# Two macaron layers with gated convolution and differential attention

A Trainium2 kernel in Tile, and a series of changes to it. Each change is traced through the code, then its result is given.

The kernel keeps the residual `x` in SBUF with features on partitions and runs two layers of `ffn`, `mixer`, `ffn`. Each weight chunk is loaded by DMA and split into a high and a low F32R part, and `mm3` adds three TensorE products per block in PSUM. `Prep` scales and splits `x` and sums its squares, so that the RMS factor is applied after the products. In `mixer`, ScalarE, VectorE and GpSimd run the 31 convolution taps, while TensorE computes the score and value products of the differential attention. Pool tags with fixed slot counts and the tracked reads and writes of each tile order the engines, and the pools of `ffn` and `mixer` use the same bytes in turn.

## The reference

~~~python
import math
import jax, jax.numpy as jnp
from jax import lax
import numpy as np
D_MODEL = 1024
BATCH = 1
SEQ = 512
DEPTH = 2
MIX_WIDTH = D_MODEL
CONV_CH = MIX_WIDTH // 2
CONV_GROUPS = 8
CONV_K = 31
DIFF_WIDTH = MIX_WIDTH - CONV_CH
HEAD_DIM = 64
N_DIFF_HEADS = DIFF_WIDTH // (2 * HEAD_DIM)
D_FF = 2816
NUM_BUCKETS = 32
MAX_DISTANCE = 128
BLOCK_Q = 128
EPS = 1e-6
IN_COLS = 2 * CONV_CH + 3 * DIFF_WIDTH
kernel_name = "hybrid_conformer_conv_diffattn_macaron"
def rms_norm(x, g):
    xf = x.astype(jnp.float32)
    y = xf * lax.rsqrt(jnp.mean(xf * xf, axis=-1, keepdims=True) + EPS)
    return (y * g.astype(jnp.float32)).astype(x.dtype)
def swiglu(h, w_gate, w_up, w_down):
    return (jax.nn.silu(h @ w_gate) * (h @ w_up)) @ w_down
def lambda_init_fn(layer_idx):
    return 0.8 - 0.6 * math.exp(-0.3 * layer_idx)
def rel_bucket(n):
    max_exact = NUM_BUCKETS // 2
    nf = jnp.maximum(n, 1).astype(jnp.float32)
    large = max_exact + (jnp.log(nf / max_exact) / math.log(MAX_DISTANCE / max_exact)
                         * (NUM_BUCKETS - max_exact)).astype(jnp.int32)
    large = jnp.minimum(large, NUM_BUCKETS - 1)
    return jnp.where(n < max_exact, n, large)
def conv_module(a, g, conv_w, conv_b, conv_norm):
    u = a * jax.nn.sigmoid(g)
    rhs = conv_w[:, None, :].astype(u.dtype)
    y = lax.conv_general_dilated(u, rhs, window_strides=(1,), padding=[(CONV_K - 1, 0)],
                                 dimension_numbers=("NWC", "WIO", "NWC"),
                                 feature_group_count=CONV_CH)
    y = y + conv_b
    return jax.nn.silu(rms_norm(y, conv_norm))
def diff_attention(q, k, v, rel_bias, lam, lam_init, subln_g):
    B, H, _, S, d = q.shape
    nb = S // BLOCK_Q
    scale = 1.0 / math.sqrt(d)
    qb = q.reshape(B, H, 2, nb, BLOCK_Q, d).transpose(3, 0, 1, 2, 4, 5)
    k_pos = jnp.arange(S, dtype=jnp.int32)
    bias_tab = rel_bias.astype(jnp.float32)
    def block(args):
        qi, i = args
        q_pos = i * BLOCK_Q + jnp.arange(BLOCK_Q, dtype=jnp.int32)
        dist = q_pos[:, None] - k_pos[None, :]
        bias = bias_tab[rel_bucket(jnp.maximum(dist, 0))].transpose(2, 0, 1)
        s = jnp.einsum("bhmqd,bhmkd->bhmqk", qi, k).astype(jnp.float32) * scale
        s = s + bias[None, :, None]
        s = jnp.where((dist >= 0)[None, None, None], s, -1e30)
        p = jax.nn.softmax(s, axis=-1)
        a = p[:, :, 0] - lam * p[:, :, 1]
        return jnp.einsum("bhqk,bhkd->bhqd", a.astype(v.dtype), v)
    o = lax.map(block, (qb, jnp.arange(nb, dtype=jnp.int32)))
    o = o.transpose(1, 0, 3, 2, 4).reshape(B, S, H, 2 * d)
    o = rms_norm(o, subln_g) * (1.0 - lam_init)
    return o.reshape(B, S, H * 2 * d)
def setup_inputs(seed: int = 0) -> dict:
    key = jax.random.key(seed)
    ks = jax.random.split(key, 24)
    f32 = jnp.float32
    def nrm(k, shape, scale):
        return jax.random.normal(k, shape, f32) * scale
    def gain(k, shape):
        return 1.0 + 0.02 * jax.random.normal(k, shape, f32)
    L = DEPTH
    return {
        "x": jax.random.normal(ks[0], (BATCH, SEQ, D_MODEL), f32),
        "rel_bias": nrm(ks[1], (NUM_BUCKETS, N_DIFF_HEADS), 0.5),
        "ffn1_norm": gain(ks[2], (L, D_MODEL)),
        "ffn1_w_gate": nrm(ks[3], (L, D_MODEL, D_FF), D_MODEL ** -0.5),
        "ffn1_w_up": nrm(ks[4], (L, D_MODEL, D_FF), D_MODEL ** -0.5),
        "ffn1_w_down": nrm(ks[5], (L, D_FF, D_MODEL), D_FF ** -0.5),
        "mix_norm": gain(ks[6], (L, D_MODEL)),
        "w_in": nrm(ks[7], (L, D_MODEL, IN_COLS), D_MODEL ** -0.5),
        "conv_w": nrm(ks[8], (L, CONV_K, CONV_CH), CONV_K ** -0.5),
        "conv_b": nrm(ks[9], (L, CONV_CH), 0.02),
        "conv_norm": gain(ks[10], (L, CONV_CH)),
        "q_norm": gain(ks[11], (L, HEAD_DIM)),
        "k_norm": gain(ks[12], (L, HEAD_DIM)),
        "lambda_q1": nrm(ks[13], (L, HEAD_DIM), 0.1),
        "lambda_k1": nrm(ks[14], (L, HEAD_DIM), 0.1),
        "lambda_q2": nrm(ks[15], (L, HEAD_DIM), 0.1),
        "lambda_k2": nrm(ks[16], (L, HEAD_DIM), 0.1),
        "subln_norm": gain(ks[17], (L, 2 * HEAD_DIM)),
        "w_out": nrm(ks[18], (L, MIX_WIDTH, D_MODEL), MIX_WIDTH ** -0.5),
        "ffn2_norm": gain(ks[19], (L, D_MODEL)),
        "ffn2_w_gate": nrm(ks[20], (L, D_MODEL, D_FF), D_MODEL ** -0.5),
        "ffn2_w_up": nrm(ks[21], (L, D_MODEL, D_FF), D_MODEL ** -0.5),
        "ffn2_w_down": nrm(ks[22], (L, D_FF, D_MODEL), D_FF ** -0.5),
    }
def reference(x, rel_bias, ffn1_norm, ffn1_w_gate, ffn1_w_up, ffn1_w_down, mix_norm, w_in,
              conv_w, conv_b, conv_norm, q_norm, k_norm, lambda_q1, lambda_k1, lambda_q2,
              lambda_k2, subln_norm, w_out, ffn2_norm, ffn2_w_gate, ffn2_w_up, ffn2_w_down):
    B, S, _ = x.shape
    H, d = N_DIFF_HEADS, HEAD_DIM
    splits = np.cumsum([CONV_CH, CONV_CH, DIFF_WIDTH, DIFF_WIDTH]).tolist()
    for l in range(DEPTH):
        x = x + 0.5 * swiglu(rms_norm(x, ffn1_norm[l]), ffn1_w_gate[l], ffn1_w_up[l], ffn1_w_down[l])
        h = rms_norm(x, mix_norm[l])
        a, g, q, k, v = jnp.split(h @ w_in[l], splits, axis=-1)
        conv_out = conv_module(a, g, conv_w[l], conv_b[l], conv_norm[l])
        q = q.reshape(B, S, H, 2, d).transpose(0, 2, 3, 1, 4)
        k = k.reshape(B, S, H, 2, d).transpose(0, 2, 3, 1, 4)
        q = rms_norm(q, q_norm[l])
        k = rms_norm(k, k_norm[l])
        v = v.reshape(B, S, H, 2 * d).transpose(0, 2, 1, 3)
        lam_init = lambda_init_fn(l)
        lam = (jnp.exp(jnp.sum(lambda_q1[l].astype(jnp.float32) * lambda_k1[l].astype(jnp.float32)))
               - jnp.exp(jnp.sum(lambda_q2[l].astype(jnp.float32) * lambda_k2[l].astype(jnp.float32)))
               + lam_init)
        diff_out = diff_attention(q, k, v, rel_bias, lam, lam_init, subln_norm[l])
        x = x + jnp.concatenate([conv_out, diff_out], axis=-1) @ w_out[l]
        x = x + 0.5 * swiglu(rms_norm(x, ffn2_norm[l]), ffn2_w_gate[l], ffn2_w_up[l], ffn2_w_down[l])
    return x
_drawn_inputs = setup_inputs
def setup_inputs(seed=0):
    import zlib
    import numpy as np
    out = dict(_drawn_inputs(seed))
    spreads = {}
    factors = {'ffn1_norm': 4.381,
     'conv_norm': 16.654,
     'q_norm': 5.292,
     'k_norm': 6.567,
     'lambda_q1': 2.735,
     'subln_norm': 15.885,
     'ffn2_norm': 6.408}
    for name, (base, spread) in spreads.items():
        noise = np.random.default_rng([zlib.crc32(name.encode()), seed]).standard_normal(out[name].shape)
        drawn = base * np.exp(spread * noise) if base else spread * noise
        out[name] = __import__('jax').numpy.asarray(drawn.astype(out[name].dtype))
    for name, factor in factors.items():
        out[name] = (out[name] * factor).astype(out[name].dtype)
    return out
~~~

## The kernel

This version passes the check below.

~~~python
import math
from contextlib import ExitStack
import numpy as np
import concourse.bass as bass
import concourse.tile as tile
from concourse import mybir
from concourse._compat import with_exitstack
from concourse.masks import make_identity
F32 = mybir.dt.float32
F32R = mybir.dt.float32r
I32 = mybir.dt.int32
AF = mybir.ActivationFunctionType
ALU = mybir.AluOpType
AX = mybir.AxisListType
P = 128
DEPTH = 2
SEQ = 512
DM = 1024
KT = DM // P
NT = SEQ // P
DFF = 2816
FT = DFF // P
HALF = FT // 2
CC = 512
CT = CC // P
TAPS = 31
PAD = TAPS - 1
HEADS = 4
HD = 64
VD = 2 * HD
NBUCKET = 32
MAXDIST = 128
EPS = 1e-6
MASK = -1e30
RLEN = 640
STATS_AT = 5
SPACE = 344
POOL_TAPS = (TAPS, 0, 0, 10)
_COLS = [
    ("ffn1_norm", KT), ("mix_norm", KT), ("ffn2_norm", KT), ("conv_w", CT * TAPS),
    ("conv_b", CT), ("conv_norm", CT), ("q_norm", 1), ("k_norm", 1), ("subln_norm", 1),
]
_AT, NPAR = {}, 0
for _n, _w in _COLS:
    _AT[_n] = NPAR
    NPAR += _w
def lambda_init(layer):
    return 0.8 - 0.6 * math.exp(-0.3 * layer)
@with_exitstack
def trunk(ctx: ExitStack, tc: tile.TileContext, xt, par, lamv, relb, onehot,
          gu1, dn1, wag, wqkv, wout, gu2, dn2, out):
    nc = tc.nc
    V, S, G, T = nc.vector, nc.scalar, nc.gpsimd, nc.tensor
    const = ctx.enter_context(tc.tile_pool(name="const", bufs=1))
    small = ctx.enter_context(tc.tile_pool(name="small", bufs=2))
    act = ctx.enter_context(tc.tile_pool(name="act", bufs=1))
    wp = ctx.enter_context(tc.tile_pool(name="wp", bufs=1))
    tmp = ctx.enter_context(tc.tile_pool(name="tmp", bufs=2))
    psum = ctx.enter_context(tc.tile_pool(name="psum", bufs=1, space=bass.MemoryType.PSUM))
    dram = ctx.enter_context(tc.tile_pool(name="dram", bufs=1, space=bass.MemoryType.DRAM))
    def f32(ap):
        return ap.bitcast(F32)
    BANKS = {"mm": 2, "sc": 2, "po": 2, "tp": 1, "y": 1}
    def bank(tag, name):
        return psum.tile([P, 512], F32, tag=tag, name=name, bufs=BANKS[tag])
    def chunk(src, eng=None, cuts=1):
        raw = wp.tile([P, 1024], F32, tag="wraw", name="wraw", bufs=4)
        hi = wp.tile([P, 1024], F32R, tag="whi", name="whi", bufs=5)
        lo = wp.tile([P, 1024], F32R, tag="wlo", name="wlo", bufs=5)
        n = 1024 // cuts
        for c in range(cuts):
            s = slice(c * n, (c + 1) * n)
            nc.sync.dma_start(raw[:, s], src[:, s])
            S.activation(hi[:, s], raw[:, s], AF.Copy)
            (eng or V).tensor_tensor(out=lo[:, s], in0=raw[:, s], in1=f32(hi[:, s]), op=ALU.subtract)
        return hi, lo
    def mm3(ps, w, x, start, stop, pin=False):
        (wh, wl), (xh, xl) = w, x
        first = T.matmul(ps, wh, xh, start=start, stop=False)
        if pin:
            tc.keep_in_program_order(first)
        T.matmul(ps, wh, xl, start=False, stop=False)
        T.matmul(ps, wl, xh, start=False, stop=stop)
    x = act.tile([P, KT, SEQ], F32, tag="x", name="x")
    acth = act.tile([P, KT, SEQ], F32R, tag="acth", name="acth")
    actl = act.tile([P, KT, SEQ], F32R, tag="actl", name="actl")
    pars = []
    for l in range(DEPTH):
        pt = const.tile([P, NPAR], F32, tag=f"par{l}", name=f"par{l}")
        pars.append(pt)
    nc.scalar.dma_start(pars[0], par[0])
    nc.sync.dma_start(x[:, 0, :], xt[0])
    lead = [chunk(gu1[0, 0, i], cuts=2) for i in range(2)]
    for k in range(1, KT):
        nc.sync.dma_start(x[:, k, :], xt[k])
    nc.gpsimd.dma_start(pars[1], par[1])
    ident = const.tile([P, P], F32, tag="ident", name="ident")
    make_identity(nc, ident)
    ones = const.tile([P, P], F32, tag="ones", name="ones")
    G.memset(ones, 1.0)
    ones_r = const.tile([P, P + SPACE], F32R, tag="ones_r", name="ones_r")[:, :P]
    V.tensor_scalar(ones_r, ones, 1.0, None, op0=ALU.mult)
    mhalf = const.tile([P, 16], F32, tag="mhalf", name="mhalf")
    G.memset(mhalf, -0.5)
    def col(l, name, i=0):
        c = _AT[name] + i
        return pars[l][:, c : c + 1]
    def rsqrt(v, n, use=""):
        y = small.tile([P, n], F32, tag=f"rs_y{n}{use}", name="rs_y")
        G.tensor_tensor(y, v, mhalf[:, :n], op=ALU.pow)
        return y
    def rows_rstd(s, dim, use="", pin=False):
        ps = bank("y", "ps_rows")
        for j in range(NT):
            mm = T.transpose(ps[:, j * P : (j + 1) * P], s[:, j * P : (j + 1) * P], ident)
            if pin:
                tc.keep_in_program_order(mm)
        v = small.tile([P, NT], F32, tag=f"rowv{use}", name="rowv")
        V.tensor_reduce(v, ps.rearrange("p (j c) -> p j c", j=NT), axis=AX.X, op=ALU.add)
        V.tensor_scalar(v, v, 1.0 / dim, EPS, op0=ALU.mult, op1=ALU.add)
        return rsqrt(v, NT, use)
    def spread(rc, tag, pin=False, split=False):
        parts, dt, left = [rc], F32, ones
        if split:
            hi = small.tile([P, NT], F32R, tag="rc_hi", name="rc_hi")
            V.tensor_scalar(hi, rc, 1.0, None, op0=ALU.mult)
            lo = small.tile([P, NT], F32, tag="rc_lo", name="rc_lo")
            V.tensor_tensor(lo, rc, f32(hi), op=ALU.subtract)
            parts, dt, left = [f32(hi), lo], F32R, ones_r
        ps = bank("y", "ps_spread")
        for n, part in enumerate(parts):
            dg = tmp.tile([P, NT, P], dt, tag=("diag", "sq")[n], name="diag", bufs=1 + n)
            V.tensor_tensor(
                dg, ident.unsqueeze(1).broadcast_to([P, NT, P]),
                part.unsqueeze(2).broadcast_to([P, NT, P]), op=ALU.mult,
            )
            mm = T.matmul(ps, left, dg.rearrange("p j c -> p (j c)"), start=n == 0, stop=n == len(parts) - 1)
            if pin:
                tc.keep_in_program_order(mm)
        r = act.tile([P, SEQ], F32, tag=tag, name=tag)
        S.activation(r, ps, AF.Copy)
        return r
    class Prep:
        def __init__(self, l, gain):
            self.l, self.gain = l, gain
            self.hi, self.lo = acth, actl
            self.s = tmp.tile([P, SEQ], F32, tag="ssum", name="ssum", bufs=1)
        def tile(self, k):
            g = col(self.l, self.gain, k)
            S.activation(self.hi[:, k, :], x[:, k, :], AF.Copy, scale=g)
            V.scalar_tensor_tensor(
                self.lo[:, k, :], x[:, k, :], g, f32(self.hi[:, k, :]), op0=ALU.mult, op1=ALU.subtract
            )
            if k == 0:
                S.activation(self.s, x[:, k, :], AF.Square)
            else:
                sq = tmp.tile([P, SEQ], F32, tag="sq", name="sq")
                S.activation(sq, x[:, k, :], AF.Square)
                G.tensor_tensor(self.s, self.s, sq, op=ALU.add)
        def __getitem__(self, k):
            return self.hi[:, k, :], self.lo[:, k, :]
    def wpart(w, b, n=P):
        return w[0][:, b * n : (b + 1) * n], w[1][:, b * n : (b + 1) * n]
    def products(pr, w, ps, i, pin=False):
        for k in range(KT):
            mm3(ps, wpart(w[i], k), pr[k], k == 0, k == KT - 1, pin=pin and k == 0)
    def first_products(pr, w, ps, early=False):
        if not early:
            rc = rows_rstd(pr.s, DM)
            r = spread(rc, "rb", split=True)
        for k in range(KT):
            if early and k == STATS_AT:
                rc = rows_rstd(pr.s, DM, pin=True)
            for i in range(2):
                mm3(ps[0][i], wpart(w[0][i], k), pr[k], k == 0, k == KT - 1, pin=early and k in (0, STATS_AT))
        for i in range(2):
            for k in range(KT):
                if early and i == 0 and k == STATS_AT:
                    r = spread(rc, "rb", pin=True)
                mm3(ps[1][i], wpart(w[1][i], k), pr[k], k == 0, k == KT - 1, pin=early and k in (0, STATS_AT))
        return rc, r
    def pair_banks(turn):
        tag = ("sc", "po", "mm")[turn % 3]
        return [bank(tag, "ps_pair") for _ in range(2)]
    def ffn(pr, gu, dn, after, lead=None, aside=None):
        with tc.tile_pool(name="ffn", bufs=1) as fp:
            r = None
            for half in range(2):
                hh = fp.tile([P, HALF, SEQ], F32R, tag="hh", name="hh")
                hl = fp.tile([P, HALF, SEQ], F32R, tag="hl", name="hl")
                held = []
                for mm in range(HALF):
                    m = half * HALF + mm
                    if m == 4 and aside:
                        aside(fp)
                    w = lead if lead and m == 0 else [chunk(gu[m, 0]), chunk(gu[m, 1])]
                    held.append((mm, w, pair_banks(m)))
                    if m == 0:
                        continue
                    if m == 1:
                        _, r = first_products(pr, [h[1] for h in held], [h[2] for h in held])
                    else:
                        for i in range(2):
                            products(pr, w, held[-1][2][i], i)
                    for n, _, ps in held:
                        gs = fp.tile([P, SEQ], F32, tag="gs", name="gs", bufs=2)
                        V.tensor_tensor(gs, ps[0], r, op=ALU.mult)
                        sg = fp.tile([P, SEQ], F32, tag="sg", name="sg", bufs=2)
                        S.activation(sg, gs, AF.Silu)
                        us = fp.tile([P, SEQ], F32, tag="us", name="us", bufs=2)
                        V.tensor_tensor(us, ps[1], r, op=ALU.mult)
                        V.tensor_tensor(us, us, sg, op=ALU.mult)
                        S.activation(hh[:, n, :], us, AF.Copy)
                        V.tensor_tensor(hl[:, n, :], us, f32(hh[:, n, :]), op=ALU.subtract)
                    held = []
                w = None
                for m in range(KT):
                    ps = bank("mm", "ps_d")
                    for kk in range(HALF):
                        b = m * HALF + kk
                        if b % 8 == 0:
                            w = chunk(dn[half, b // 8])
                        mm3(ps, wpart(w, b % 8), (hh[:, kk, :], hl[:, kk, :]), kk == 0, kk == HALF - 1)
                    V.scalar_tensor_tensor(x[:, m, :], ps, 0.5, x[:, m, :], op0=ALU.mult, op1=ALU.add)
                    if half == 1:
                        after(m)
    bias = const.tile([P, HEADS, SEQ], F32, tag="bias", name="bias")
    def make_bias(bp):
        ext = small.tile([NBUCKET + 1, HEADS], F32, tag="relb", name="relb", bufs=1)
        V.memset(ext, MASK)
        nc.gpsimd.dma_start(ext[:NBUCKET, :], relb)
        oh = bp.tile([NBUCKET + 1, RLEN], F32, tag="oneh", name="oneh", bufs=1)
        nc.gpsimd.dma_start(oh, onehot)
        row = bp.tile([HEADS, RLEN], F32, tag="brow", name="brow", bufs=1)
        for a, n in ((0, 512), (512, RLEN - 512)):
            ps = bank("tp", "ps_bias")
            T.matmul(ps[:HEADS, :n], ext, oh[:, a : a + n], start=True, stop=True)
            V.tensor_scalar(row[:, a : a + n], ps[:HEADS, :n], -1.0, None, op0=ALU.mult)
        d1 = dram.tile([HEADS, RLEN], F32, tag="d1", name="d1")
        d2 = dram.tile([HEADS, P, RLEN], F32, tag="d2", name="d2")
        nc.gpsimd.dma_start(d1, row)
        nc.gpsimd.dma_start(d2, d1.unsqueeze(1).broadcast_to([HEADS, P, RLEN]))
        skew = bass.AP(d2.tensor, d2.offset + P - 1, [[RLEN - 1, P], [P * RLEN, HEADS], [1, SEQ]])
        nc.gpsimd.dma_start(bias, skew)
    nlam, gq, gsub, ghalf = [], [], [], []
    def make_scalars(bp):
        for l in range(DEPTH):
            lv = bp.tile([P, 4, HD], F32, tag="lamv", name="lamv", bufs=1)
            nc.gpsimd.dma_start(lv, lamv[l].partition_broadcast(P))
            pr = bp.tile([P, 2, HD], F32, tag="lamp", name="lamp", bufs=1)
            V.tensor_tensor(pr[:, 0, :], lv[:, 0, :], lv[:, 1, :], op=ALU.mult)
            V.tensor_tensor(pr[:, 1, :], lv[:, 2, :], lv[:, 3, :], op=ALU.mult)
            d = small.tile([P, 2], F32, tag="lamd", name="lamd", bufs=1)
            V.tensor_reduce(d, pr, axis=AX.X, op=ALU.add)
            e = small.tile([P, 2], F32, tag="lame", name="lame", bufs=1)
            S.activation(e, d, AF.Exp)
            nl = const.tile([P, 1], F32, tag=f"nlam{l}", name=f"nlam{l}")
            V.scalar_tensor_tensor(nl, e[:, 1:2], -lambda_init(l), e[:, 0:1], op0=ALU.add, op1=ALU.subtract)
            nlam.append(nl)
            g = const.tile([P, 2], F32, tag=f"gq{l}", name=f"gq{l}")
            V.memset(g, 0.0)
            for m in range(2):
                d = slice(m * HD, (m + 1) * HD)
                V.scalar_tensor_tensor(
                    g[d, m : m + 1], col(l, "q_norm")[d], -1.0 / math.sqrt(HD), col(l, "k_norm")[d],
                    op0=ALU.mult, op1=ALU.mult,
                )
            gq.append(g)
            g = const.tile([P, 1], F32, tag=f"gsub{l}", name=f"gsub{l}")
            V.tensor_scalar(g, col(l, "subln_norm"), 1.0 - lambda_init(l), None, op0=ALU.mult)
            gsub.append(g)
            g = const.tile([P, CT], F32, tag=f"ghalf{l}", name=f"ghalf{l}")
            c = _AT["conv_norm"]
            V.tensor_scalar(g, pars[l][:, c : c + CT], 0.5, None, op0=ALU.mult)
            ghalf.append(g)
            c = _AT["conv_w"]
            V.tensor_scalar(pars[l][:, c : c + CT * TAPS], pars[l][:, c : c + CT * TAPS], 0.5, None, op0=ALU.mult)
    def mixer(l, pr, after):
        with tc.tile_pool(name="mix", bufs=1) as mp, tc.tile_pool(name="mt", bufs=2) as mt:
            us = [None] * CT
            row = {}
            turn = iter(range(12))
            held = []
            def conv_in(c):
                w = [chunk(wag[l, c, i], V if c < 3 else G) for i in range(2)]
                held.append((c, w, pair_banks(next(turn))))
                if c == 0:
                    return
                if c == 1:
                    rc, row["b"] = first_products(pr, [h[1] for h in held], [h[2] for h in held], early=True)
                    rc2 = row["c2"] = small.tile([P, NT], F32, tag="rc2", name="rc2")
                    V.scalar_tensor_tensor(rc2, rc, 1.0 / HD, rc, op0=ALU.mult, op1=ALU.mult)
                    row["c"] = rc
                else:
                    for i in range(2):
                        products(pr, w, held[-1][2][i], i)
                for n, _, ps in held:
                    gl = mt.tile([P, SEQ], F32, tag="gl", name="gl", bufs=1)
                    V.tensor_tensor(gl, ps[1], row["b"], op=ALU.mult)
                    S.activation(gl, gl, AF.Tanh, scale=0.5)
                    al = mt.tile([P, SEQ], F32, tag="al", name="al", bufs=1)
                    V.scalar_tensor_tensor(al, gl, 1.0, ps[0], op0=ALU.add, op1=ALU.mult)
                    u = mp.tile([P, PAD + SEQ], F32, tag="u", name="u", bufs=4)
                    G.memset(u[:, :PAD], 0.0)
                    V.tensor_tensor(u[:, PAD:], al, row["b"], op=ALU.mult)
                    us[n] = u
                held.clear()
            qz = mp.tile([P, 2, HEADS, SEQ], F32, tag="qz", name="qz")
            kt = mp.tile([P, HEADS, SEQ], F32, tag="kt", name="kt")
            vv = mp.tile([P, NT, HEADS, VD], F32, tag="vv", name="vv")
            wts, qns = {}, {}
            def project(which, pair):
                if pair == 0:
                    wts[which] = [chunk(wqkv[l, which, kc], G) for kc in range(KT // 2)]
                w = wts[which]
                js = (2 * pair, 2 * pair + 1)
                ps = pair_banks(next(turn))
                rc, rc2 = row["c"], row["c2"]
                for k in range(KT):
                    wh, wl = wpart(w[k // 2], k % 2, 512)
                    xh, xl = pr[k]
                    for n, j in enumerate(js):
                        t = slice(j * P, (j + 1) * P)
                        T.matmul(ps[n], xh[:, t], wh, start=k == 0, stop=False)
                        T.matmul(ps[n], xh[:, t], wl, start=False, stop=False)
                        T.matmul(ps[n], xl[:, t], wh, start=False, stop=k == KT - 1)
                if which == 2:
                    for n, j in enumerate(js):
                        S.activation(vv[:, j].rearrange("p h d -> p (h d)"), ps[n], AF.Copy, scale=rc[:, j : j + 1])
                    return
                rcp = rc[:, js[0] : js[1] + 1].unsqueeze(2).broadcast_to([P, 2, 8])
                rcp2 = rc2[:, js[0] : js[1] + 1].unsqueeze(2).broadcast_to([P, 2, 8])
                ss = small.tile([P, 2, 8], F32, tag="qkss", name="qkss", bufs=2)
                for n, j in enumerate(js):
                    sq = tmp.tile([P, SEQ], F32, tag="sq", name="sq")
                    S.activation(sq, ps[n], AF.Square)
                    V.tensor_reduce(ss[:, n, :], sq.rearrange("p (g d) -> p g d", d=HD), axis=AX.X, op=ALU.add)
                V.tensor_tensor(ss, ss, rcp2, op=ALU.mult)
                v = small.tile([P, 16], F32, tag="qkv", name="qkv", bufs=2)
                V.tensor_scalar(v, ss.rearrange("p j g -> p (j g)"), EPS, None, op0=ALU.add)
                rq = rsqrt(v, 16).rearrange("p (j g) -> p j g", j=2)
                rqs = small.tile([P, 2, 8], F32, tag="rqs", name="rqs", bufs=2)
                V.tensor_tensor(rqs, rq, rcp, op=ALU.mult)
                for n, j in enumerate(js):
                    qn = mt.tile([P, SEQ], F32, tag="e0", name="qn", bufs=4)
                    V.tensor_tensor(
                        qn.rearrange("p (g d) -> p g d", d=HD), ps[n].rearrange("p (g d) -> p g d", d=HD),
                        rqs[:, n, :].unsqueeze(2).broadcast_to([P, 8, HD]), op=ALU.mult,
                    )
                    qns[which, j] = qn, ps[n]
            def to_features(which, pair):
                for j in (2 * pair, 2 * pair + 1):
                    qn, pt = qns[which, j]
                    for h in range(HEADS):
                        T.transpose(pt[:, h * P : (h + 1) * P], qn[:, h * P : (h + 1) * P], ident)
                    pt = pt.rearrange("p (h t) -> p h t", h=HEADS)
                    t = slice(j * P, (j + 1) * P)
                    if which == 1:
                        S.activation(kt[:, :, t], pt, AF.Copy)
                    else:
                        for m in range(2):
                            S.activation(qz[:, m, :, t], pt, AF.Copy, scale=gq[l][:, m : m + 1])
            ch, cl = acth, actl
            ys = [None] * CT
            csum = mp.tile([P, SEQ], F32, tag="csum", name="csum")
            def conv_square(c, y):
                if c == 0:
                    S.activation(csum, y, AF.Square)
                else:
                    sq = mt.tile([P, SEQ], F32, tag="csq", name="csq", bufs=1)
                    S.activation(sq, y, AF.Square)
                    G.tensor_tensor(csum, csum, sq, op=ALU.add)
            def conv_taps(c, n):
                wc = _AT["conv_w"] + c * TAPS
                yp = None
                if n:
                    yp = mp.tile([P, SEQ], F32, tag="yp%d" % (n < TAPS), name="yp")
                    G.tensor_scalar(yp, us[c][:, 0:SEQ], pars[l][:, wc : wc + 1], col(l, "conv_b", c),
                                    op0=ALU.mult, op1=ALU.add)
                    for t in range(1, n):
                        p = mt.tile([P, SEQ], F32, tag="prod", name="prod")
                        S.activation(p, us[c][:, t : t + SEQ], AF.Copy, scale=pars[l][:, wc + t : wc + t + 1])
                        G.tensor_tensor(yp, yp, p, op=ALU.add)
                if n == TAPS:
                    ys[c] = yp
                    conv_square(c, yp)
                    return
                y = bank("y", "ps_y")
                if not n:
                    V.tensor_scalar(y, us[c][:, 0:SEQ], pars[l][:, wc : wc + 1], col(l, "conv_b", c),
                                    op0=ALU.mult, op1=ALU.add)
                else:
                    V.tensor_scalar(y, us[c][:, n : n + SEQ], pars[l][:, wc + n : wc + n + 1], None, op0=ALU.mult)
                for t in range(n + 1 if n else 1, TAPS):
                    V.scalar_tensor_tensor(y, us[c][:, t : t + SEQ], pars[l][:, wc + t : wc + t + 1], y,
                                           op0=ALU.mult, op1=ALU.add)
                ys[c] = us[c][:, PAD:]
                if n:
                    V.tensor_tensor(ys[c], y, yp, op=ALU.add)
                else:
                    S.activation(ys[c], y, AF.Copy)
                conv_square(c, ys[c])
            def conv_finish():
                rcv = spread(rows_rstd(csum, CC, "c"), "rb")
                for c in range(CT):
                    z = ys[c]
                    hg = ghalf[l][:, c : c + 1]
                    G.tensor_tensor(z, z, rcv, op=ALU.mult)
                    th = mt.tile([P, SEQ], F32, tag="gl", name="th", bufs=1)
                    S.activation(th, z, AF.Tanh, scale=hg)
                    V.scalar_tensor_tensor(z, th, 1.0, z, op0=ALU.add, op1=ALU.mult)
                    S.activation(ch[:, c, :], z, AF.Copy, scale=hg)
                    V.scalar_tensor_tensor(cl[:, c, :], z, hg, f32(ch[:, c, :]), op0=ALU.mult, op1=ALU.subtract)
            steps = [(i, h) for i in reversed(range(NT)) for h in range(HEADS)]
            sums, pos, maps, ats = {}, {}, {}, {}
            def softmaxes(i, h):
                W = (i + 1) * P
                tq = slice(i * P, W)
                if h == 0:
                    sums[i] = small.tile([P, 2, HEADS], F32, tag="sums", name="sums")
                pm = []
                for m in range(2):
                    sc = bank("sc", "ps_sc")[:, :W]
                    T.matmul(sc, qz[:, m, h, tq], kt[:, h, :W], start=True, stop=True)
                    e = mt.tile([P, SEQ], F32, tag=f"e{m}", name="e", bufs=4 - 2 * m)
                    mn = small.tile([P, 1], F32, tag=f"mn{m}", name="mn")
                    V.tensor_tensor_reduce(
                        out=e[:, :W], in0=sc, in1=bias[:, h, SEQ - W :], scale=1.0, scalar=3e38,
                        op0=ALU.add, op1=ALU.min, accum_out=mn,
                    )
                    S.activation(e[:, :W], e[:, :W], AF.Exp, bias=mn, scale=-1.0,
                                 accum_out=sums[i][:, m, h : h + 1])
                    pm.append(e)
                r2 = small.tile([P, 1], F32, tag="r2", name="r2")
                V.reciprocal(r2, sums[i][:, 1, h : h + 1])
                c2 = small.tile([P, 1], F32, tag="c2", name="c2")
                V.scalar_tensor_tensor(c2, r2, nlam[l], sums[i][:, 0, h : h + 1], op0=ALU.mult, op1=ALU.mult)
                V.scalar_tensor_tensor(pm[0][:, :W], pm[1][:, :W], c2, pm[0][:, :W], op0=ALU.mult, op1=ALU.add)
                maps[i, h] = pm[0]
            def keys_first(i, h):
                pt = bank("tp", "ps_at")
                for j in range(i + 1):
                    t = slice(j * P, (j + 1) * P)
                    T.transpose(pt[:, t], maps[i, h][:, t], ident)
                at = mt.tile([P, SEQ], F32, tag="at", name="at")
                S.activation(at[:, : (i + 1) * P], pt[:, : (i + 1) * P], AF.Copy)
                ats[i, h] = at
            def values(i, h):
                if h == 0:
                    pos[i] = bank("po", "ps_o")
                for j in range(i + 1):
                    T.matmul(pos[i][:, h * VD : (h + 1) * VD], ats[i, h][:, j * P : (j + 1) * P], vv[:, j, h, :],
                             start=j == 0, stop=j == i)
                if h < HEADS - 1:
                    return
                po = pos[i]
                sq = tmp.tile([P, SEQ], F32, tag="sq", name="sq")
                S.activation(sq, po, AF.Square)
                so = small.tile([P, HEADS], F32, tag="so", name="so")
                V.tensor_reduce(so, sq.rearrange("p (h d) -> p h d", h=HEADS), axis=AX.X, op=ALU.add)
                r1 = small.tile([P, HEADS], F32, tag="r1", name="r1")
                V.reciprocal(r1, sums[i][:, 0, :])
                V.tensor_tensor(so, so, r1, op=ALU.mult)
                V.scalar_tensor_tensor(so, so, 1.0 / VD, r1, op0=ALU.mult, op1=ALU.mult)
                V.tensor_scalar(so, so, EPS, None, op0=ALU.add)
                ro = rsqrt(so, HEADS)
                V.tensor_tensor(r1, r1, ro, op=ALU.mult)
                ov = mt.tile([P, HEADS, VD], F32, tag="ov", name="ov")
                V.tensor_tensor(
                    ov, po.rearrange("p (h d) -> p h d", h=HEADS),
                    r1.unsqueeze(2).broadcast_to([P, HEADS, VD]), op=ALU.mult,
                )
                outs[i] = ov
            outs = {}
            def block_out(i):
                tq = slice(i * P, (i + 1) * P)
                po = pos[i]
                for h in range(HEADS):
                    T.transpose(po[:, h * P : (h + 1) * P], outs[i][:, h, :], ident)
                pt = po.rearrange("p (h t) -> p h t", h=HEADS)
                S.activation(ch[:, CT:, tq], pt, AF.Copy, scale=gsub[l])
                V.scalar_tensor_tensor(
                    cl[:, CT:, tq], pt, gsub[l], f32(ch[:, CT:, tq]), op0=ALU.mult, op1=ALU.subtract
                )
            def attend(n):
                if n < len(steps):
                    softmaxes(*steps[n])
                if 2 <= n < len(steps) + 2:
                    keys_first(*steps[n - 2])
                if 3 <= n < len(steps) + 3:
                    values(*steps[n - 3])
                if n >= 5 and steps[n - 5][1] == HEADS - 1:
                    block_out(steps[n - 5][0])
            for c in range(CT - 1):
                conv_in(c)
            project(1, 0)
            project(1, 1)
            to_features(1, 0)
            project(0, 0)
            to_features(1, 1)
            project(0, 1)
            to_features(0, 0)
            conv_in(CT - 1)
            to_features(0, 1)
            project(2, 0)
            project(2, 1)
            for c in range(CT):
                conv_taps(c, POOL_TAPS[c])
            for n in range(len(steps) + 5):
                attend(n)
            conv_finish()
            for half, t in ((0, slice(0, SEQ)), (1, slice(SEQ // 2, SEQ)), (1, slice(0, SEQ // 2))):
                if t.stop == SEQ:
                    w = [None] * 4
                for m in range(KT):
                    if w[m // 2] is None:
                        w[m // 2] = chunk(wout[l, half, m // 2], G)
                    ps = bank("mm", "ps_out")[:, : t.stop - t.start]
                    for kk in range(4):
                        k = half * 4 + kk
                        mm3(ps, wpart(w[m // 2], (m % 2) * 4 + kk), (ch[:, k, t], cl[:, k, t]), kk == 0, kk == 3)
                    V.tensor_tensor(x[:, m, t], ps, x[:, m, t], op=ALU.add)
                    if half == 1 and t.start == 0 and m < KT // 2:
                        after(m)
            for m in range(KT // 2, KT):
                after(m)
    pr = Prep(0, "ffn1_norm")
    for k in range(KT):
        pr.tile(k)
    def aside(bp):
        make_bias(bp)
        make_scalars(bp)
    for l in range(DEPTH):
        nxt = {}
        def then(l2, gain):
            def after(m):
                if m == 0:
                    nxt["p"] = Prep(l2, gain)
                nxt["p"].tile(m)
            return after
        def last(m):
            nc.sync.dma_start(out[m], x[:, m, :])
        ffn(pr, gu1[l], dn1[l], then(l, "mix_norm"), *((lead, aside) if l == 0 else ()))
        mixer(l, nxt["p"], then(l, "ffn2_norm"))
        ffn(nxt["p"], gu2[l], dn2[l], then(l + 1, "ffn1_norm") if l + 1 < DEPTH else last)
        pr = nxt["p"]
def _buckets():
    oh = np.zeros((NBUCKET + 1, RLEN), np.float32)
    exact = NBUCKET // 2
    for n in range(RLEN):
        d = SEQ - 1 - n
        if d < 0:
            b = NBUCKET
        elif d < exact:
            b = d
        else:
            b = exact + int(math.log(d / exact) / math.log(MAXDIST / exact) * (NBUCKET - exact) + 1e-9)
            b = min(b, NBUCKET - 1)
        oh[b, n] = 1.0
    return oh
def _layout(inp):
    a = {k: np.asarray(v) for k, v in inp.items()}
    L = DEPTH
    arr = {}
    arr["xt"] = np.ascontiguousarray(a["x"][0].T).reshape(KT, P, SEQ)
    cols = []
    for n, w in _COLS:
        v = a[n]
        if n == "conv_w":
            v = v.reshape(L, TAPS, CT, P).transpose(0, 3, 2, 1).reshape(L, P, CT * TAPS)
        elif n in ("q_norm", "k_norm"):
            v = np.concatenate([v, v], axis=1).reshape(L, P, 1)
        else:
            v = v.reshape(L, w, P).transpose(0, 2, 1)
        cols.append(v)
    arr["par"] = np.concatenate(cols, axis=2)
    arr["lamv"] = np.stack([a["lambda_q1"], a["lambda_k1"], a["lambda_q2"], a["lambda_k2"]], axis=1)
    arr["relb"] = a["rel_bias"]
    arr["onehot"] = _buckets()
    for f in (1, 2):
        g, u = (a[f"ffn{f}_w_{s}"].reshape(L, KT, P, FT, P).transpose(0, 3, 2, 1, 4) for s in ("gate", "up"))
        arr[f"gu{f}"] = np.stack([g, u], axis=2).reshape(L, FT, 2, P, KT * P)
        d = a[f"ffn{f}_w_down"].reshape(L, 2, HALF, P, KT, P).transpose(0, 1, 4, 2, 3, 5)
        d = d.reshape(L, 2, HALF, 8, P, P).transpose(0, 1, 2, 4, 3, 5)
        arr[f"dn{f}"] = d.reshape(L, 2, HALF, P, 1024)
    w = a["w_in"]
    ag = w[:, :, : 2 * CC].reshape(L, KT, P, 2, CT, P).transpose(0, 4, 3, 2, 1, 5)
    arr["wag"] = ag.reshape(L, CT, 2, P, KT * P)
    q = w[:, :, 2 * CC :].reshape(L, KT // 2, 2, P, 3, 512).transpose(0, 4, 1, 3, 2, 5)
    arr["wqkv"] = q.reshape(L, 3, KT // 2, P, 1024)
    o = a["w_out"].reshape(L, 2, 4, P, 4, 2, P).transpose(0, 1, 4, 3, 5, 2, 6)
    arr["wout"] = o.reshape(L, 2, 4, P, 1024)
    return {k: np.ascontiguousarray(v) for k, v in arr.items()}
_ORDER = ["xt", "par", "lamv", "relb", "onehot", "gu1", "dn1", "wag", "wqkv", "wout", "gu2", "dn2"]
def kernel(**inputs):
    import concourse.bacc as bacc
    from concourse.bass_utils import run_bass_kernel_spmd
    arrays = _layout(inputs)
    nc = bacc.Bacc("TRN2", target_bir_lowering=False, num_devices=1)
    args = [
        nc.dram_tensor(f"in_{n}", arrays[n].shape, mybir.dt.from_np(arrays[n].dtype), kind="ExternalInput").ap()
        for n in _ORDER
    ]
    args.append(nc.dram_tensor("out_0", (KT, P, SEQ), F32, kind="ExternalOutput").ap())
    with tile.TileContext(nc, schedule_with_timeline_sim=True) as tc:
        trunk(tc, *args)
    r = run_bass_kernel_spmd(nc, [{f"in_{n}": arrays[n] for n in _ORDER}], core_ids=[0])
    o = np.asarray(r.results[0]["out_0"]).reshape(DM, SEQ)
    return np.ascontiguousarray(o.T).reshape(1, SEQ, DM)
~~~

## The check

Each version is built for the chip and then run in the instruction-level simulator with its race detector on. The run must end, and the outputs must be finite and agree with the reference within bounds. A version can fail by a data race (a PSUM bank conflict among them), a semaphore race, a deadlock, NaN or inf, wrong values, a read of memory that it has not written, or a refusal by the build. The simulator fills memory that was never written with NaN and refuses most reads of bytes that still belong to an earlier tile. Tile gives a tile its slot at its first write; tiles of one tag take their slots in the order in which the code first writes them, while other ready work may be reordered; a deadlock over slots is found when the kernel is built.

## Change 1, to the kernel above

~~~diff
--- before.py
+++ after.py
@@ -21,6 +21,7 @@
 DFF = 2816
 FT = DFF // P
 HALF = FT // 2
+ALIGN = 2048
 CC = 512
 CT = CC // P
 TAPS = 31
@@ -34,7 +35,6 @@
 MASK = -1e30
 RLEN = 640
 STATS_AT = 5
-SPACE = 344
 POOL_TAPS = (TAPS, 0, 0, 10)
 _COLS = [
     ("ffn1_norm", KT), ("mix_norm", KT), ("ffn2_norm", KT), ("conv_w", CT * TAPS),
@@ -81,7 +81,7 @@
             tc.keep_in_program_order(first)
         T.matmul(ps, wh, xl, start=False, stop=False)
         T.matmul(ps, wl, xh, start=False, stop=stop)
-    x = act.tile([P, KT, SEQ], F32, tag="x", name="x")
+    x = act.tile([P, KT, SEQ], F32, tag="x", name="x", align_bytes=ALIGN)
     acth = act.tile([P, KT, SEQ], F32R, tag="acth", name="acth")
     actl = act.tile([P, KT, SEQ], F32R, tag="actl", name="actl")
     pars = []
@@ -98,16 +98,25 @@
     make_identity(nc, ident)
     ones = const.tile([P, P], F32, tag="ones", name="ones")
     G.memset(ones, 1.0)
-    ones_r = const.tile([P, P + SPACE], F32R, tag="ones_r", name="ones_r")[:, :P]
+    ones_r = const.tile([P, P], F32R, tag="ones_r", name="ones_r")
     V.tensor_scalar(ones_r, ones, 1.0, None, op0=ALU.mult)
-    mhalf = const.tile([P, 16], F32, tag="mhalf", name="mhalf")
-    G.memset(mhalf, -0.5)
     def col(l, name, i=0):
         c = _AT[name] + i
         return pars[l][:, c : c + 1]
     def rsqrt(v, n, use=""):
-        y = small.tile([P, n], F32, tag=f"rs_y{n}{use}", name="rs_y")
-        G.tensor_tensor(y, v, mhalf[:, :n], op=ALU.pow)
+        sh = small.tile([P, n], I32, tag=f"rs_i{n}{use}", name="rs_i")
+        V.tensor_scalar(sh, v.bitcast(I32), 1, None, op0=ALU.logical_shift_right)
+        y0 = small.tile([P, n], I32, tag=f"rs_0{n}{use}", name="rs_0")
+        V.tensor_scalar(y0, sh, -1.0, 1597463007.0, op0=ALU.mult, op1=ALU.add)
+        y = f32(y0)
+        for it in range(3):
+            a = small.tile([P, n], F32, tag=f"rs_a{n}{use}", name="rs_a")
+            V.scalar_tensor_tensor(a, y, -0.5, y, op0=ALU.mult, op1=ALU.mult)
+            b = small.tile([P, n], F32, tag=f"rs_b{n}{use}", name="rs_b")
+            V.tensor_tensor(b, a, v, op=ALU.mult)
+            y2 = small.tile([P, n], F32, tag=f"rs_y{n}{use}", name="rs_y")
+            V.scalar_tensor_tensor(y2, b, 1.5, y, op0=ALU.add, op1=ALU.mult)
+            y = y2
         return y
     def rows_rstd(s, dim, use="", pin=False):
         ps = bank("y", "ps_rows")
@@ -243,11 +252,11 @@
         skew = bass.AP(d2.tensor, d2.offset + P - 1, [[RLEN - 1, P], [P * RLEN, HEADS], [1, SEQ]])
         nc.gpsimd.dma_start(bias, skew)
     nlam, gq, gsub, ghalf = [], [], [], []
-    def make_scalars(bp):
+    def make_scalars():
         for l in range(DEPTH):
-            lv = bp.tile([P, 4, HD], F32, tag="lamv", name="lamv", bufs=1)
+            lv = tmp.tile([P, 4, HD], F32, tag="sq", name="lamv")
             nc.gpsimd.dma_start(lv, lamv[l].partition_broadcast(P))
-            pr = bp.tile([P, 2, HD], F32, tag="lamp", name="lamp", bufs=1)
+            pr = tmp.tile([P, 2, HD], F32, tag="diag", name="lamp", bufs=1)
             V.tensor_tensor(pr[:, 0, :], lv[:, 0, :], lv[:, 1, :], op=ALU.mult)
             V.tensor_tensor(pr[:, 1, :], lv[:, 2, :], lv[:, 3, :], op=ALU.mult)
             d = small.tile([P, 2], F32, tag="lamd", name="lamd", bufs=1)
@@ -527,9 +536,7 @@
     pr = Prep(0, "ffn1_norm")
     for k in range(KT):
         pr.tile(k)
-    def aside(bp):
-        make_bias(bp)
-        make_scalars(bp)
+    make_scalars()
     for l in range(DEPTH):
         nxt = {}
         def then(l2, gain):
@@ -540,7 +547,7 @@
             return after
         def last(m):
             nc.sync.dma_start(out[m], x[:, m, :])
-        ffn(pr, gu1[l], dn1[l], then(l, "mix_norm"), *((lead, aside) if l == 0 else ()))
+        ffn(pr, gu1[l], dn1[l], then(l, "mix_norm"), *((lead, make_bias) if l == 0 else ()))
         mixer(l, nxt["p"], then(l, "ffn2_norm"))
         ffn(nxt["p"], gu2[l], dn2[l], then(l + 1, "ffn1_norm") if l + 1 < DEPTH else last)
         pr = nxt["p"]
~~~

The change computes `rsqrt` on the vector engine from an integer seed and three Newton steps, moves `make_scalars` ahead of the first `ffn` with `lv` and `pr` under tags `sq` and `diag`, and aligns `x` instead of padding `ones_r`. Two things are to be checked: whether `rsqrt` converges to the required accuracy from its seed, and whether the shared `sq` and `diag` slots are granted without a cycle.

`V.tensor_scalar(sh, v.bitcast(I32), 1, None, op0=ALU.logical_shift_right)` shifts raw bits exactly. The next line runs in fp32: the Trainium skill's page "VectorE: DVE Perf Modes" says integers are exact only below 2^24. Near 2^30 fp32 steps by 64 or 128, which moves the seed by about 2^-16 beside its inherent 3.4 percent. Each trip forms y·(1.5 − 0.5·v·y²) and turns a relative error e into 1.5·e²: 1.8e-3, 5e-6, 4e-11. `EPS` keeps `v` positive, so only fp32 rounding remains.

Tag `sq` has two slots. Seven `sq` tiles of `Prep.tile`, each read by one GpSimd add, come first, then `lv` twice, each read by two products, then the low `dg` of `spread`. The one `diag` slot goes to `pr` twice, then to the high `dg`. Each taker waits only for readers earlier in the code, which need no later tile, so no circle closes.

Aligning `x` costs at most 2016 bytes. With `mp` and `mt` the pools take at most 210880 of about 212,800 bytes.

Verdict: it passes the check.

Result: the version passed the check.

## Change 2, on top of change 1

~~~diff
--- before.py
+++ after.py
@@ -21,7 +21,6 @@
 DFF = 2816
 FT = DFF // P
 HALF = FT // 2
-ALIGN = 2048
 CC = 512
 CT = CC // P
 TAPS = 31
@@ -52,10 +51,10 @@
     nc = tc.nc
     V, S, G, T = nc.vector, nc.scalar, nc.gpsimd, nc.tensor
     const = ctx.enter_context(tc.tile_pool(name="const", bufs=1))
-    small = ctx.enter_context(tc.tile_pool(name="small", bufs=2))
     act = ctx.enter_context(tc.tile_pool(name="act", bufs=1))
     wp = ctx.enter_context(tc.tile_pool(name="wp", bufs=1))
     tmp = ctx.enter_context(tc.tile_pool(name="tmp", bufs=2))
+    small = ctx.enter_context(tc.tile_pool(name="small", bufs=2))
     psum = ctx.enter_context(tc.tile_pool(name="psum", bufs=1, space=bass.MemoryType.PSUM))
     dram = ctx.enter_context(tc.tile_pool(name="dram", bufs=1, space=bass.MemoryType.DRAM))
     def f32(ap):
@@ -81,7 +80,7 @@
             tc.keep_in_program_order(first)
         T.matmul(ps, wh, xl, start=False, stop=False)
         T.matmul(ps, wl, xh, start=False, stop=stop)
-    x = act.tile([P, KT, SEQ], F32, tag="x", name="x", align_bytes=ALIGN)
+    x = act.tile([P, KT, SEQ], F32, tag="x", name="x")
     acth = act.tile([P, KT, SEQ], F32R, tag="acth", name="acth")
     actl = act.tile([P, KT, SEQ], F32R, tag="actl", name="actl")
     pars = []
@@ -254,9 +253,9 @@
     nlam, gq, gsub, ghalf = [], [], [], []
     def make_scalars():
         for l in range(DEPTH):
-            lv = tmp.tile([P, 4, HD], F32, tag="sq", name="lamv")
+            lv = small.tile([P, 4, HD], F32, tag="lamv", name="lamv", bufs=1)
             nc.gpsimd.dma_start(lv, lamv[l].partition_broadcast(P))
-            pr = tmp.tile([P, 2, HD], F32, tag="diag", name="lamp", bufs=1)
+            pr = small.tile([P, 2, HD], F32, tag="lamp", name="lamp", bufs=1)
             V.tensor_tensor(pr[:, 0, :], lv[:, 0, :], lv[:, 1, :], op=ALU.mult)
             V.tensor_tensor(pr[:, 1, :], lv[:, 2, :], lv[:, 3, :], op=ALU.mult)
             d = small.tile([P, 2], F32, tag="lamd", name="lamd", bufs=1)
@@ -410,7 +409,7 @@
                     S.activation(ys[c], y, AF.Copy)
                 conv_square(c, ys[c])
             def conv_finish():
-                rcv = spread(rows_rstd(csum, CC, "c"), "rb")
+                rcv = spread(rows_rstd(csum, CC, "c"), "rcv")
                 for c in range(CT):
                     z = ys[c]
                     hg = ghalf[l][:, c : c + 1]
@@ -463,21 +462,18 @@
                 if h < HEADS - 1:
                     return
                 po = pos[i]
+                se = small.tile([P, HEADS], F32, tag="se", name="se")
+                V.scalar_tensor_tensor(se, sums[i][:, 0, :], VD * EPS, sums[i][:, 0, :], op0=ALU.mult, op1=ALU.mult)
                 sq = tmp.tile([P, SEQ], F32, tag="sq", name="sq")
                 S.activation(sq, po, AF.Square)
                 so = small.tile([P, HEADS], F32, tag="so", name="so")
                 V.tensor_reduce(so, sq.rearrange("p (h d) -> p h d", h=HEADS), axis=AX.X, op=ALU.add)
-                r1 = small.tile([P, HEADS], F32, tag="r1", name="r1")
-                V.reciprocal(r1, sums[i][:, 0, :])
-                V.tensor_tensor(so, so, r1, op=ALU.mult)
-                V.scalar_tensor_tensor(so, so, 1.0 / VD, r1, op0=ALU.mult, op1=ALU.mult)
-                V.tensor_scalar(so, so, EPS, None, op0=ALU.add)
+                G.tensor_tensor(so, so, se, op=ALU.add)
                 ro = rsqrt(so, HEADS)
-                V.tensor_tensor(r1, r1, ro, op=ALU.mult)
                 ov = mt.tile([P, HEADS, VD], F32, tag="ov", name="ov")
                 V.tensor_tensor(
                     ov, po.rearrange("p (h d) -> p h d", h=HEADS),
-                    r1.unsqueeze(2).broadcast_to([P, HEADS, VD]), op=ALU.mult,
+                    ro.unsqueeze(2).broadcast_to([P, HEADS, VD]), op=ALU.mult,
                 )
                 outs[i] = ov
             outs = {}
~~~

The change reorders the pools, drops the alignment of `x`, gives `lamv`, `lamp` and `rcv` their own tags, and rewrites the normalization in `values` around `se`. Two things are to be checked: whether `ro` together with `gsub` gives `ov` the reference's RMS scale over `VD`, and whether all pools fit in SBUF with `rb`, `rcv`, `lamv` and `lamp` held at once.

`se` holds 128·EPS·s², where s is the first softmax's row sum in `sums[i][:, 0, :]`. `so` is the sum of `po` squared over the 128 columns of a head. After `G.tensor_tensor(so, so, se, op=ALU.add)` it equals 128·(mean(po²) + EPS·s²). With po = s·o this is 128·s²·(mean(o²) + EPS), so `po` times `ro` equals o·rsqrt(mean(o²) + EPS) divided by √128 = 11.31.

The removed line with `1.0 / VD` carried the division that turned the sum into a mean. `gsub` is still `subln_norm` times `1.0 - lambda_init(l)`, and `block_out` applies nothing else. All four heads therefore enter `ch[:, CT:, tq]` and `cl` 11.31 times too small, and the half 1 products of `wout` add that to `x` in both layers.

The pools do fit. `small` gains 1024 for `lamv` and 512 for `lamp`, `se` replaces `r1` at 64 bytes, and `rcv` adds 2048 beside `rb`: 212448 of about 212,800 bytes. The run ends with finite, wrong outputs.

Verdict: it gives wrong values.

Result: the version gave wrong values.

~~~text
output 0 (1, 512, 1024): relative error 8.456e-01 (under 2e-2 is asked for); farthest at (0, 144, 750): -16.468717575073242 for 100.18202209472656
~~~

## Change 3, on top of change 1

~~~diff
--- before.py
+++ after.py
@@ -21,7 +21,6 @@
 DFF = 2816
 FT = DFF // P
 HALF = FT // 2
-ALIGN = 2048
 CC = 512
 CT = CC // P
 TAPS = 31
@@ -52,10 +51,10 @@
     nc = tc.nc
     V, S, G, T = nc.vector, nc.scalar, nc.gpsimd, nc.tensor
     const = ctx.enter_context(tc.tile_pool(name="const", bufs=1))
-    small = ctx.enter_context(tc.tile_pool(name="small", bufs=2))
     act = ctx.enter_context(tc.tile_pool(name="act", bufs=1))
     wp = ctx.enter_context(tc.tile_pool(name="wp", bufs=1))
     tmp = ctx.enter_context(tc.tile_pool(name="tmp", bufs=2))
+    small = ctx.enter_context(tc.tile_pool(name="small", bufs=2))
     psum = ctx.enter_context(tc.tile_pool(name="psum", bufs=1, space=bass.MemoryType.PSUM))
     dram = ctx.enter_context(tc.tile_pool(name="dram", bufs=1, space=bass.MemoryType.DRAM))
     def f32(ap):
@@ -81,7 +80,7 @@
             tc.keep_in_program_order(first)
         T.matmul(ps, wh, xl, start=False, stop=False)
         T.matmul(ps, wl, xh, start=False, stop=stop)
-    x = act.tile([P, KT, SEQ], F32, tag="x", name="x", align_bytes=ALIGN)
+    x = act.tile([P, KT, SEQ], F32, tag="x", name="x")
     acth = act.tile([P, KT, SEQ], F32R, tag="acth", name="acth")
     actl = act.tile([P, KT, SEQ], F32R, tag="actl", name="actl")
     pars = []
@@ -254,9 +253,9 @@
     nlam, gq, gsub, ghalf = [], [], [], []
     def make_scalars():
         for l in range(DEPTH):
-            lv = tmp.tile([P, 4, HD], F32, tag="sq", name="lamv")
+            lv = small.tile([P, 4, HD], F32, tag="lamv", name="lamv", bufs=1)
             nc.gpsimd.dma_start(lv, lamv[l].partition_broadcast(P))
-            pr = tmp.tile([P, 2, HD], F32, tag="diag", name="lamp", bufs=1)
+            pr = small.tile([P, 2, HD], F32, tag="lamp", name="lamp", bufs=1)
             V.tensor_tensor(pr[:, 0, :], lv[:, 0, :], lv[:, 1, :], op=ALU.mult)
             V.tensor_tensor(pr[:, 1, :], lv[:, 2, :], lv[:, 3, :], op=ALU.mult)
             d = small.tile([P, 2], F32, tag="lamd", name="lamd", bufs=1)
@@ -410,7 +409,7 @@
                     S.activation(ys[c], y, AF.Copy)
                 conv_square(c, ys[c])
             def conv_finish():
-                rcv = spread(rows_rstd(csum, CC, "c"), "rb")
+                rcv = spread(rows_rstd(csum, CC, "c"), "rcv")
                 for c in range(CT):
                     z = ys[c]
                     hg = ghalf[l][:, c : c + 1]
~~~

The change moves pool `small` behind `tmp`, drops the alignment of `x`, and gives `lamv`, `lamp` and `rcv` slots of their own. Two things are to be checked: whether all pools fit in SBUF during `mixer` with these added slots, and whether `ffn` and mixer tiles at their new addresses are first written only after earlier owners of those bytes are finished.

`const` holds 11264 bytes, `act` 53248 with both `rb` and `rcv`, `wp` 57344, `tmp` 8192, and `small` 2528 + 1024 + 512 = 4064 with `lamv` and `lamp`. That is 134112. `mp` adds 47616 and `mt` 30720, in total 212448. The Trainium skill's page "SBUF — State Buffer" gives 224 KiB less 16 KiB of descriptor scratch, which is 212992 bytes. No tile asks for alignment, so the sum needs no padding.

The single `lamv` slot passes to layer 1 after two VectorE products of layer 0, and `lamp` after its reduction. `rb` passes from `row["b"]` to the next `r` after the writes of `u`. Layer 1's `rcv` waits for layer 0's four GpSimd products.

The `ffn` tiles that follow a mixer are first written from `r`, which sums all of `x` after the output products have consumed the convolution and the attention. Mixer tiles follow `pr[7]`, hence the last read of `hh` and `hl`. The `memset` of `u` alone lacks that input, and the readers of `oneh` and `brow` in the first `ffn` do not feed `x`; there the slots are granted only after the old tiles' accessors.

Verdict: it passes the check.

Result: the version passed the check.
